# A change to a kernel

A Trainium2 kernel in Tile. Each change is traced through the code before it is run; then its result is given, and at the end why.

## The inputs

From the reference program:

~~~python
D_MODEL = 2048
BATCH = 1
SEQ = 256
DEPTH = 1
GRID_W = 64
CTX_LEN = 256
EPS = 1e-6
N_MOD = 6
ATTN_WIDTH = D_MODEL // 2
ATTN_HEAD_DIM = 64
ATTN_VDIM = 2 * ATTN_HEAD_DIM
ATTN_HEADS = ATTN_WIDTH // ATTN_VDIM
ATTN_QK = ATTN_HEADS * 2 * ATTN_HEAD_DIM
Q_BLOCK = 128
ROPE_BASE = 10000.0
REC_WIDTH = D_MODEL // 2
REC_KDIM = 128
REC_VDIM = 128
REC_HEADS = REC_WIDTH // REC_VDIM
REC_K = REC_HEADS * REC_KDIM
REC_CHUNK = 64
FFN_DIM = 256 * ((8 * D_MODEL // 3 + 255) // 256)
CONV_W = 3
IN_SPLITS = (ATTN_QK, ATTN_WIDTH, REC_K, REC_K, REC_WIDTH,
             ATTN_QK, REC_K, REC_WIDTH, D_MODEL, D_MODEL)
CTX_KV_WIDTH = ATTN_QK + ATTN_WIDTH + 2 * REC_K + REC_WIDTH
IN_WIDTH = CTX_KV_WIDTH + ATTN_QK + REC_K + REC_WIDTH + 2 * D_MODEL
kernel_name = "hybrid_diffattn_hgrn2_convffn_dit"
_first_inputs = setup_inputs
_narrow_inputs = setup_inputs
~~~

The reference program's inputs, by name, type and shape:

~~~text
x: float32 [1, 256, 2048]
c: float32 [1, 2048]
ctx: float32 [1, 256, 2048]
c_ctx: float32 [2048]
w_mod: float32 [1, 2048, 12288]
b_mod: float32 [1, 12288]
norm1_w: float32 [1, 2048]
w_in: float32 [1, 2048, 12288]
lam_q1: float32 [1, 64]
lam_k1: float32 [1, 64]
lam_q2: float32 [1, 64]
lam_k2: float32 [1, 64]
subln_w: float32 [1, 128]
rec_lb: float32 [2, 2, 1024]
rec_gnorm_w: float32 [1, 1024]
w_branch_attn: float32 [1, 1024, 2048]
w_branch_rec: float32 [1, 1024, 2048]
w_out: float32 [1, 2048, 2048]
norm2_w: float32 [1, 2048]
w_up: float32 [1, 2048, 11264]
conv_w: float32 [1, 3, 11264]
conv_b: float32 [1, 11264]
w_down: float32 [1, 5632, 2048]
final_norm_w: float32 [2048]
~~~

## The kernel

This version passes the check below. Parts that the changes do not touch are left out, as marked.

~~~python
from contextlib import ExitStack
import concourse.bass as bass
import concourse.tile as tile
from concourse import mybir
from concourse.masks import make_identity
from concourse._compat import with_exitstack
F32 = mybir.dt.float32
F32R = mybir.dt.float32r
U32 = mybir.dt.uint32
AF = mybir.ActivationFunctionType
ALU = mybir.AluOpType
AX = mybir.AxisListType
PSUM = bass.MemoryType.PSUM
P = 128
D = 2048
T = 256
KT = D // P
EPS = 1e-6
FT = 44
LAM_INIT = 0.8 - 0.6 * 1.0
AK, AV, RFF, RFB, RI, AQ, RQ, RG, GA, GR = 0, 8, 16, 24, 32, 40, 48, 56, 64, 80
GROUP0 = [AK, AV, AK + 1, AV + 1, RFF, RFB, RI]
NB = 10
C1 = 3
BG_ATT0 = 0.5
BG_ATT, BG_REC, BG_MRG = 0.7, 0.1, 0.6
LEVELS = [1, 2, 4, 8, 16, 32, 64, 128]
_COLS = {}
_n = 0
for _name, _w in (("bmod", 96), ("n1w", 16), ("n2w", 16), ("fnw", 16), ("cw", 264), ("cb", 88), ("subw", 1),
                  ("gw", 8), ("lb", 32)):
    _COLS[_name] = (_n, _w)
    _n += _w
NCST = _n
@with_exitstack
def body(ctx, tc, cst_d, sel_d, cb_d, ccol_d, wn_d, xT_d, xc_d, lam_d, rope_d, mask_d, wm_d, wg0_d, win_d, wba_d,
         wbr_d, wout_d, wu0_d, wup_d, wdn_d, out_d):
    nc = tc.nc
    act, dve, pool, pe, dma = nc.scalar, nc.vector, nc.gpsimd, nc.tensor, nc.sync
    cpool = ctx.enter_context(tc.tile_pool(name="cpool", bufs=1))
    stg = ctx.enter_context(tc.tile_pool(name="stg", bufs=1))
    big = ctx.enter_context(tc.tile_pool(name="big", bufs=1))
    acc = ctx.enter_context(tc.tile_pool(name="acc", bufs=3, space=PSUM))
    cst = cpool.tile([P, NCST], F32, name="cst")
    def col(name, i=0, n=1):
        o, w = _COLS[name]
        return cst[:, o + i:o + i + n]
    ident = cpool.tile([P, P], F32, name="ident")
    make_identity(nc, ident)
    ones = cpool.tile([P, P], F32, name="ones")
    pool.memset(ones, 1.0)
    epst = cpool.tile([P, 1], F32, name="epst")
    pool.memset(epst, EPS)
    def stage(src, n):
        raw = stg.tile([P, 1024], F32, tag="raw", name="raw", bufs=4)
        dma.dma_start(raw[:, :n], src)
        hi = stg.tile([P, 1024], F32R, tag="whi", name="whi", bufs=3)
        lo = stg.tile([P, 1024], F32R, tag="wlo", name="wlo", bufs=3)
        with tc.high_priority(offset=400):
            act.copy(hi[:, :n], raw[:, :n])
            dve.tensor_sub(lo[:, :n], raw[:, :n], hi[:, :n].bitcast(F32))
        return hi, lo
    def mm3(ps, wh, wl, xh, xl, first, last):
        pe.matmul(ps, wh, xh, start=first, stop=False)
        pe.matmul(ps, wh, xl, start=False, stop=False)
        pe.matmul(ps, wl, xh, start=False, stop=last)
    flows = []
    bg_rate = [0.0, 0.0]
    depth = [2]
    bgf = [None]
    held, age = [], [2]
    def background_end(least=0):
        while held and held[0][0] >= least:
            _, raw, c_, dst = held.pop(0)
            dve.scalar_tensor_tensor(raw, raw, 1.0, c_, op0=ALU.mult, op1=ALU.mult, accum_out=dst)
    def tick(n):
        for item in held:
# ... lines 78 to 91 left out
    def start(gen):
        flows.append([gen, 0])
        tick(0)
    def drain():
        while flows:
            tick(1)
    def gemm(ps, units, xs):
        k = 0
        for src, n in units:
            hi, lo = stage(src, n)
            for i in range(n // P):
                mm3(ps, hi[:, i * P:(i + 1) * P], lo[:, i * P:(i + 1) * P], xs[k][:, 0], xs[k][:, 1], k == 0,
                    k == len(xs) - 1)
                k += 1
            tick(2)
        assert k == len(xs)
    def gemm2_unit(ps, src, n, xs, k):
        hi, lo = stage(src, n)
        for i in range(n // P):
            c_ = slice(i * P, (i + 1) * P)
            pe.matmul(ps, hi[:, c_], xs[k][:, :, :T], start=k == 0, stop=False)
            pe.matmul(ps[:, :T], lo[:, c_], xs[k][:, 0, :T], start=False, stop=k == len(xs) - 1)
            k += 1
        tick(1)
        return k
    def gemm2(tiles_, xs):
        ks = [0] * len(tiles_)
        for u in range(len(tiles_[0][1])):
            for i, (ps, units) in enumerate(tiles_):
                ks[i] = gemm2_unit(ps, *units[u], xs, ks[i])
        assert all(k == len(xs) for k in ks)
    def fold(dst, ps):
        act.copy(dst, ps[:, :T])
        dve.tensor_add(dst, dst, ps[:, T:])
    modv = cpool.tile([P, 96], F32, name="modv")
    modp = cpool.tile([P, 64, 2], F32, name="modp")
    sel = cpool.tile([P, 2], F32, name="sel")
    hx = [None] * KT
    xpair = [big.tile([P, 2, 512], F32, tag="x1", name=f"xp{i}", bufs=4) for i in range(4)]
    xraw = [xpair[k // 2][:, k % 2] for k in range(8)]
    xraw += [big.tile([P, 512], F32, tag="ar", name=f"xraw{k}", bufs=16) for k in range(8, KT)]
    g0raw = {}
    with ExitStack() as es:
        st = es.enter_context(tc.tile_pool(name="st", bufs=1))
        sps = es.enter_context(tc.tile_pool(name="sps", bufs=1, space=PSUM))
        def bank(name):
            return sps.tile([P, 512], F32, tag="b", name=name, bufs=5)
        ccol = st.tile([P, 2, KT], F32, name="ccol")
        dma.dma_start(ccol, ccol_d)
        csg = st.tile([P, 2, KT], F32, name="csg")
        act.activation(csg, ccol, AF.Sigmoid)
        cz = st.tile([P, KT, 32], F32, name="cz")
        pool.memset(cz, 0.0)
        for v in range(2):
            dve.tensor_mul(cz[:, :, v], ccol[:, v], csg[:, v])
        nraw = {}
        def mm(*args, **kw):
            tc.keep_in_program_order(pe.matmul(*args, **kw))
        def nat_load(q):
            for i in range(4):
                r = st.tile([P, 4, 256], F32, tag="nraw", name="nraw", bufs=NB)
                dma.dma_start(r, wn_d[q, i])
                nraw[q, i] = r
        def nat(q):
            nb = bank("nat")
            for k in range(KT):
                g = k % 4
                mm(nb[32 * g:32 * g + 32, :256], cz[:, k], nraw[q, k // 4][:, k % 4], start=k < 4, stop=k >= KT - 4)
            ns = st.tile([P, 256], F32, tag="ns", name="ns", bufs=2)
            act.copy(ns, nb[:, :256])
            return nb, ns
        def nat_sum(nb, ns):
            for i in range(2):
                mm(nb[:, 256 + 2 * i:258 + 2 * i], ns[:, i * P:(i + 1) * P], sel, start=True, stop=True)
        w1 = st.tile([P, KT, 2], F32, name="w1")
        sh = st.tile([P, KT, 2], F32, name="sh")
        b1 = st.tile([P, KT], F32, name="b1")
        def make_h(k, nb, pin=lambda ins: ins):
            pin(dve.tensor_scalar(w1[:, k], nb[:, 256:258], b1[:, k:k + 1], col("n1w", k), op0=ALU.add,
                                  op1=ALU.mult))
            dve.tensor_scalar(sh[:, k], nb[:, 258:260], col("bmod", k), None, op0=ALU.add)
            hx[k] = big.tile([P, 2, 512], F32R, tag="h", name=f"h{k}", bufs=16)
            hf = st.tile([P, 512], F32, tag="hf", name="hf", bufs=2)
            for v in range(2):
                c_ = slice(v * 256, (v + 1) * 256)
                act.activation(hx[k][:, 0, c_], xraw[k][:, c_], AF.Identity, scale=w1[:, k, v:v + 1],
                               bias=sh[:, k, v:v + 1])
                dve.tensor_scalar(hf[:, c_], xraw[k][:, c_], w1[:, k, v:v + 1], sh[:, k, v:v + 1], op0=ALU.mult,
                                  op1=ALU.add)
            dve.tensor_sub(hx[k][:, 1], hf, hx[k][:, 0].bitcast(F32))
        def k_step(k, tiles_):
            hi, lo = staged[k]
            for i in tiles_:
                c_ = slice(i * P, (i + 1) * P)
                mm(g0[i], hi[:, c_], hx[k][:, 0], start=k == 0, stop=False)
                mm(g0[i], lo[:, c_], hx[k][:, 0], start=False, stop=False)
                mm(g0[i], hi[:, c_], hx[k][:, 1], start=False, stop=k == KT - 1)
        wraw, staged = {}, {}
        def w_load(k):
            wraw[k] = stg.tile([P, 1024], F32, tag="raw", name="raw", bufs=4)
            dma.dma_start(wraw[k][:, :896], wg0_d[k])
        def w_split(k, pin=lambda ins: ins):
            hi = stg.tile([P, 1024], F32R, tag="whi", name="whi", bufs=3)
            lo = stg.tile([P, 1024], F32R, tag="wlo", name="wlo", bufs=3)
            act.copy(hi[:, :896], wraw[k][:, :896])
            pin(dve.tensor_sub(lo[:, :896], wraw[k][:, :896], hi[:, :896].bitcast(F32)))
            staged[k] = hi, lo
        warm0 = st.tile([P, 1], F32, name="warm0")
        act.activation(warm0, epst, AF.Sqrt)
        ssq = bank("ssq")
        for k in range(0, KT, 2):
            sq = big.tile([P, 2, 512], F32, tag="h", name="sq", bufs=16)
            last = k == KT - 2
            if k < 8:
                dma.dma_start(xpair[k // 2], xc_d[:, k:k + 2])
                act.activation(sq, xpair[k // 2], AF.Square)
            else:
                if k == 8:
                    dma.dma_start(sel, sel_d)
                for i in range(2):
                    dma.dma_start(xraw[k + i], xc_d[:, k + i])
                act.activation(sq[:, 0], xraw[k], AF.Square)
                dve.tensor_mul(sq[:, 1], xraw[k + 1], xraw[k + 1])
            if not last:
                dve.tensor_add(sq[:, 0], sq[:, 0], sq[:, 1])
            for i in range(1 + last):
                pe.matmul(ssq, ones, sq[:, i], start=k == 0, stop=last and i == 1)
        nat_load(0)
        w_load(0)
        dma.dma_start(cst, cst_d)
        rstd = st.tile([P, 512], F32, name="rstd")
        act.activation(rstd, ssq, AF.Sqrt, bias=epst, scale=1.0 / D)
        tc.keep_in_program_order(dve.reciprocal(rstd, rstd))
        def scale_x(k):
            if k < KT:
                tc.keep_in_program_order(dve.tensor_mul(xraw[k], xraw[k], rstd))
        scale_x(0)
        g0 = [acc.tile([P, 512], F32, tag="acc", name="acc") for _ in range(3)]
        g0 += [bank("g0") for _ in range(4)]
        for q in range(KT + 1):
            if q + 1 < KT:
                nat_load(q + 1)
                w_load(q + 1)
            if q > 1:
                w_split(q - 1)
            if q == 0:
                tc.keep_in_program_order(dve.tensor_scalar_add(b1, col("bmod", 16, KT), 1.0))
                w_split(0, tc.keep_in_program_order)
            n0, n1 = {1: (3, 4), 2: (2, 4)}.get(q, (0, C1))
            if q > 0:
                k_step(q - 1, range(n0))
            if q < KT:
                nb, ns = nat(q)
            if q > 0:
                k_step(q - 1, range(n0, n1))
            if q < KT:
                with tc.high_priority(offset=600):
                    nat_sum(nb, ns)
                    make_h(q, nb, *([tc.keep_in_program_order] if q == 0 else []))
                if q == 0:
                    scale_x(1)
                scale_x(q + 2)
            if q > 0:
                k_step(q - 1, range(n1, 7))
        g0sb = []
        for i in range(7):
            r = big.tile([P, 512], F32, tag="ar", name=f"g0sb{i}", bufs=16)
            if i % 2:
                dve.tensor_copy(r, g0[i])
            else:
                act.copy(r, g0[i])
            g0raw[GROUP0[i]] = r
        cb = [big.tile([P, 1024], F32, tag="x1", name=f"cb{i}", bufs=4) for i in range(2)]
        sg = big.tile([P, 1024], F32, tag="x1", name="sg", bufs=4)
        for i in range(2):
            dma.dma_start(cb[i], cb_d[:, i * 1024:(i + 1) * 1024])
            tc.keep_in_program_order(act.activation(sg, cb[i], AF.Sigmoid))
            tc.keep_in_program_order(dve.tensor_mul(cb[i], cb[i], sg))
    def in_units(t):
        return [(win_d[t, 0], 1024), (win_d[t, 1], 1024)]
    def in_tile(t):
        if t in g0raw:
            return g0raw[t]
        ps = acc.tile([P, 512], F32, tag="acc", name="acc")
        if t < AQ:
            gemm(ps, in_units(t), hx)
            return ps
        gemm2([(ps, in_units(t))], hx)
        return ps
    def in_tile_early(t):
        ps = in_tile(t)
        r = big.tile([P, 512], F32, tag="ar", name=f"early{t}", bufs=16)
        act.copy(r, ps)
        g0raw[t] = r
    def gates(j, dst):
        for i, base in enumerate((GA, GR)):
            ps = in_tile(base + j)
            fold(dst[:, i], ps)
            act.activation(dst[:, i], dst[:, i], AF.Sigmoid)
        return [dst[:, 0], dst[:, 1]]
    bg = [(t, half) for half in range(2) for t in range(32, 96)]
    with ExitStack() as esa:
        bg_rate[0] = BG_ATT
        lane = [True]
        def background(n):
            for _ in range(n):
                if bg:
                    t, half = bg.pop(0)
                    if lane[0]:
                        raw = big.tile([P, 1024], F32, tag="x1", name="bgraw", bufs=4)
                    else:
                        raw = stg.tile([P, 1024], F32, tag="raw", name="raw", bufs=4)
                    dma.dma_start(raw, wm_d[t - 32, half])
                    held.append([0, raw, cb[half], modp[:, t - 32, half:half + 1]])
        bgf[0] = background
        att = []
        with ExitStack() as es:
            at = es.enter_context(tc.tile_pool(name="at", bufs=1))
            aps = es.enter_context(tc.tile_pool(name="aps", bufs=1, space=PSUM))
            rope = at.tile([P, 2, T], F32, name="rope")
            dma.dma_start(rope, rope_d)
            ls = at.tile([P, 6], F32, name="ls")
            lj = at.tile([P, 64], F32, name="lj")
            lamt = at.tile([P, 256], F32, name="lamt")
# ... lines 316 to 323 left out
            subw = at.tile([P, 1], F32, name="subw")
            dve.tensor_scalar_mul(subw, col("subw"), 1.0 - LAM_INIT)
            shuf = [(i + 16) % 32 for i in range(32)]
            def rope_apply(out, src):
                rot = at.tile([P, T], F32, tag="rot", name="rot", bufs=2)
                dve.stream_shuffle(rot, src, shuf)
                t1 = at.tile([P, T], F32, tag="t1", name="t1", bufs=2)
                pool.tensor_tensor(t1, src, rope[:, 0, :], ALU.mult)
                pool.tensor_tensor(rot, rot, rope[:, 1, :], ALU.mult)
                dve.tensor_add(out, t1, rot)
            def head(h, kT, vr, qT):
                yield 3
                aT = at.tile([P, 2, 4, T], F32R, tag="aT", name="aT", bufs=1)
                prob = []
                def scores(m):
                    z = at.tile([P, 8], F32, tag="z", name="z", bufs=4)
                    pp = []
                    S = aps.tile([P, 2, 512], F32, tag="S", name="S")
                    c_ = slice(m * P, (m + 1) * P)
                    for i, (a, b) in enumerate(((0, 0), (0, 1), (1, 0))):
                        for c in range(2):
                            r_ = slice(64 * c, 64 * c + 64)
                            ins = pe.matmul(S[:, c], qT[r_, a, c_], kT[r_, b], start=i == 0, stop=i == 2)
                            if i or c:
                                tc.keep_in_program_order(ins)
                    dve.reduce_max(z[:, 0:2], S, axis=AX.X)
                    dve.tensor_scalar_mul(z[:, 2:4], z[:, 0:2], -0.125)
                    for c in range(2):
                        p = at.tile([P, 512], F32, tag="p", name="p", bufs=4)
                        act.activation(p, S[:, c], AF.Exp, bias=z[:, 2 + c:3 + c], scale=0.125,
                                       accum_out=z[:, 4 + c:5 + c])
                        pp.append(p)
                    dve.reciprocal(z[:, 6:8], z[:, 4:6])
                    dve.tensor_mul(z[:, 7:8], z[:, 7:8], nlam)
                    dve.tensor_scalar(pp[1], pp[1], z[:, 7:8], None, op0=ALU.mult)
                    dve.scalar_tensor_tensor(pp[0], pp[0], z[:, 6:7], pp[1], op0=ALU.mult, op1=ALU.add)
                    prob.append(pp[0])
                def turn(m):
                    tp = aps.tile([P, 4, P], F32, tag="tp", name="tp", bufs=2)
                    for i in range(4):
                        pe.transpose(tp[:, i], prob[m][:, i * P:(i + 1) * P], ident)
                    c_ = slice(m * P, (m + 1) * P)
                    act.copy(aT[:, 0, :, c_], tp)
                    dve.tensor_sub(aT[:, 1, :, c_], tp, aT[:, 0, :, c_].bitcast(F32))
                scores(0)
                yield 2
                scores(1)
                yield 2
                tp = aps.tile([P, 4, P], F32, tag="tp", name="tp", bufs=2)
                for i in range(4):
                    pe.transpose(tp[:, i], vr[:, i * P:(i + 1) * P], ident)
                vn = at.tile([P, 2, 4, P], F32R, tag="vn", name="vn", bufs=1)
                act.copy(vn[:, 0], tp)
                dve.tensor_sub(vn[:, 1], tp, vn[:, 0].bitcast(F32))
                yield 2
# ... lines 379 to 382 left out
                ops = aps.tile([P, 2, T], F32, tag="o", name="ops")
                for i in range(4):
                    mm3(ops[:, 0], vn[:, 0, i], vn[:, 1, i], aT[:, 0, i], aT[:, 1, i], i == 0, i == 3)
                o = at.tile([P, T], F32, tag="o", name="o", bufs=2)
                act.copy(o, ops[:, 0])
                osq = at.tile([P, T], F32, tag="osq", name="osq")
                act.activation(osq, ops[:, 0], AF.Square)
                yield 2
                pe.matmul(ops[:, 1], ones, osq, start=True, stop=True)
                rs = at.tile([P, 2, T], F32, tag="rs", name="rs")
                act.activation(rs[:, 0], ops[:, 1], AF.Sqrt, bias=epst, scale=1.0 / P)
                dve.reciprocal(rs[:, 1], rs[:, 0])
                dve.scalar_tensor_tensor(o, o, subw, rs[:, 1], op0=ALU.mult, op1=ALU.mult)
                a = big.tile([P, 2, T], F32R, tag="ar", name=f"att{h}", bufs=16)
                act.copy(a[:, 0], o)
                dve.tensor_sub(a[:, 1], o, a[:, 0].bitcast(F32))
                att.append(a)
            for h in range(8):
                bg_rate[0] = BG_ATT0 if h < 2 else BG_ATT
                ks = in_tile(AK + h)
                kf = at.tile([P, 512], F32, tag="kf", name="kf")
                act.copy(kf[:, 256:], ks[:, 256:])
                kr = at.tile([P, T], F32, tag="qkr", name="kr", bufs=2)
                act.copy(kr, ks[:, :256])
                rope_apply(kf[:, :256], kr)
                kT = at.tile([P, 2, 512], F32R, tag="kT", name="kT", bufs=2)
                act.copy(kT[:, 0], kf)
                dve.tensor_sub(kT[:, 1], kf, kT[:, 0].bitcast(F32))
                vs = in_tile(AV + h)
                if AV + h in g0raw:
                    vr = vs
                else:
                    vr = big.tile([P, 512], F32, tag="ar", name="vr", bufs=16)
                    act.copy(vr, vs)
                qs = in_tile(AQ + h)
                qr = at.tile([P, T], F32, tag="qkr", name="qr", bufs=2)
                fold(qr, qs)
                rope_apply(qr, qr)
                qT = at.tile([P, 2, T], F32R, tag="qT", name="qT", bufs=2)
                act.copy(qT[:, 0], qr)
                dve.tensor_sub(qT[:, 1], qr, qT[:, 0].bitcast(F32))
                start(head(h, kT, vr, qT))
# ... lines 425 to 428 left out
        background_end()
        lane[0], age[0] = False, 8
        rraw = [big.tile([P, 4, T], F32, tag="x1", name=f"rraw{i}", bufs=4) for i in range(2)]
        rrstd = cpool.tile([P, T], F32, name="rrstd")
        with ExitStack() as es:
            rt = es.enter_context(tc.tile_pool(name="rt", bufs=1))
            rps = es.enter_context(tc.tile_pool(name="rps", bufs=1, space=PSUM))
            masks = rt.tile([P, 7, P], F32, name="masks")
            dma.dma_start(masks, mask_d)
            onet = ones[:, 0:1].broadcast_to([P, T])
            sqacc = rt.tile([P, T], F32, name="sqacc")
            sqlast = rt.tile([P, T], F32, name="sqlast")
            lb = rt.tile([P, 8, 16], F32, name="lb")
# ... lines 442 to 447 left out
            dve.tensor_add(lb[:, 3], lb[:, 1], lb[:, 2])
            dve.reciprocal(lb[:, 4], lb[:, 3])
            dve.tensor_mul(lb[:, 5], lb[:, 1], lb[:, 4])
            dve.tensor_scalar(lb[:, 6], lb[:, 5], -1.0, 1.0, op0=ALU.mult, op1=ALU.add)
            PLs, PCs = [], []
            for i in range(2):
                t_ = rt.tile([P, 3, T + 1], F32, name=f"PL{i}")
                pool.memset(t_[:, :, 0:1], 0.0)
                PLs.append(t_)
                t_ = rt.tile([P, 2, T + 1], F32, name=f"PC{i}")
                pool.memset(t_[:, :, 0:1], 0.0)
                PCs.append(t_)
            def head(h, kkq, kc, PL, PC, vr):
                q = kkq[:, 2]
                KQ = rt.tile([P, 2, 2, T], F32, tag="KQ", name="KQ")
                act.activation(KQ[:, 0, 0], PC[:, 0, 1:], AF.Exp, bias=PC[:, 0, T:T + 1], scale=-1.0)
                act.activation(KQ[:, 0, 1], PC[:, 1, 0:T], AF.Exp)
                act.activation(KQ[:, 1, 0], PL[:, 1, 1:], AF.Exp)
                act.activation(KQ[:, 1, 1], PL[:, 0, 0:T], AF.Exp, bias=PL[:, 0, T:T + 1], scale=-1.0)
                dve.tensor_mul(KQ[:, 0], KQ[:, 0], kc)
                ksum = rt.tile([P, T], F32, tag="sq", name="ksum")
                pool.tensor_tensor(ksum, kkq[:, 0], kkq[:, 1], ALU.add)
                pool.tensor_tensor(KQ[:, 1], KQ[:, 1], kkq[:, 2:3].broadcast_to([P, 2, T]), ALU.mult)
                flat = PL.rearrange("p d t -> p (d t)")
                W = T + 1
                AL = flat[:, W + 1:W + 1 + 2 * T]
                AR = flat[:, 0:2 * W + 2].rearrange("p (d t) -> p d t", d=2)[:, :, 0:T]
                def level(li):
# ... lines 476 to 481 left out
                    E = big.tile([P, 2, T], F32, tag="ar", name="E", bufs=16)
                    Ev = E.rearrange("p d (n w c) -> p d n w c", w=2, c=c)
                    Lm = kkq[:, 0::2].rearrange("p d (n w c) -> p d n w c", w=2, c=c)[:, :, :, 0]
                    Rm = kkq[:, 1:3].rearrange("p d (n w c) -> p d n w c", w=2, c=c)[:, :, :, 1]
                    eng = pool if li in (3, 5) else dve
                    eng.tensor_tensor(Ev[:, :, :, 0], rl, Lv, ALU.subtract)
                    eng.tensor_tensor(Ev[:, :, :, 1], Rv, rr, ALU.subtract)
                    act.activation(E, E, AF.Exp)
                    eng = pool if li in (2, 4) else dve
                    eng.tensor_tensor(Ev[:, :, :, 0], Ev[:, :, :, 0], Lm, ALU.mult)
                    eng.tensor_tensor(Ev[:, :, :, 1], Ev[:, :, :, 1], Rm, ALU.mult)
                    return E
                yield 1
                tp = rps.tile([P, 4, P], F32, tag="aux", name="tp", bufs=2)
                for i in range(4):
                    pe.transpose(tp[:, i], vr[:, i * P:(i + 1) * P], ident)
                vn = rt.tile([P, 4, P], F32, tag="vn", name="vn", bufs=2)
                act.copy(vn, tp)
                E7 = level(7)
                yield 2 if h in (0, 1, 7) else 1
                kt_ = rps.tile([P, 4, P], F32, tag="aux", name="ktp", bufs=2)
                for i in range(4):
                    pe.transpose(kt_[:, i], KQ[:, 0, i // 2, (i % 2) * P:(i % 2 + 1) * P], ident)
                kn = big.tile([P, 4, P], F32, tag="ar", name="kn", bufs=16)
                act.copy(kn, kt_)
                E = level(0)
                yield 1
                dc = rps.tile([P, 4, P], F32, tag="aux", name="dc", bufs=2)
                pe.matmul(dc[:, 1], E7[:, 0, 0:P], E7[:, 1, P:], start=True, stop=True)
                pe.matmul(dc[:, 2], E7[:, 0, P:], E7[:, 1, 0:P], start=True, stop=True)
                for m in range(2):
                    pe.matmul(dc[:, 3 * m], ksum[:, m * P:(m + 1) * P], q[:, m * P:(m + 1) * P], start=True, stop=True)
                S4 = rt.tile([P, 4, P], F32, tag="S4", name="S4")
                act.copy(S4, dc)
                yield 1
                sp = rps.tile([P, 4, P], F32, tag="aux", name="stp", bufs=2)
                for d in range(2):
                    for i in range(2):
                        pe.matmul(sp[:, d], kn[:, 2 * d + i], vn[:, 2 + i], start=i == 0, stop=i == 1)
                stn = rt.tile([P, 2, P], F32, tag="stn", name="stn", bufs=2)
                act.copy(stn, sp[:, 0:2])
                for li in range(7):
                    En = level(li + 1) if li < 6 else None
                    yield 1
                    lvp = rps.tile([P, 2, P], F32, tag="lv", name="lv", bufs=3)
                    for m in range(2):
                        pe.matmul(lvp[:, m], E[:, 0, m * P:(m + 1) * P], E[:, 1, m * P:(m + 1) * P],
                                  start=True, stop=True)
                    for m in range(2):
                        dve.copy_predicated(out=S4[:, 3 * m], mask=masks[:, li].bitcast(U32), data=lvp[:, m])
                    E = En
                yield 2
                op = rps.tile([P, 4, P], F32, tag="aux", name="op", bufs=2)
                o2 = op[:, 0:2].rearrange("p a b -> p (a b)")
                pe.matmul(o2, stn[:, 0], KQ[:, 1, 0], start=True, stop=False)
                pe.matmul(o2, stn[:, 1], KQ[:, 1, 1], start=False, stop=False)
                pe.matmul(o2, vn[:, 0], S4[:, 0:2].rearrange("p a b -> p (a b)"), start=False, stop=False)
                pe.matmul(o2, vn[:, 1], S4[:, 2:4].rearrange("p a b -> p (a b)"), start=False, stop=True)
                oo = rraw[h // 4][:, h % 4]
                act.copy(oo, o2)
                if h == 7:
                    act.activation(sqlast, o2, AF.Square)
                elif h == 0:
                    pool.tensor_tensor(sqacc, oo, oo, ALU.mult)
                else:
                    sq = rt.tile([P, T], F32, tag="sq", name="sq")
                    pool.tensor_tensor(sq, oo, oo, ALU.mult)
                    pool.tensor_tensor(sqacc, sqacc, sq, ALU.add)
            background(max(0, len(bg) - 64))
            background_end()
            g01 = big.tile([P, 2, 2, T], F32, tag="x1", name="g01", bufs=4)
            depth[0] = 1
            bg_rate[0] = BG_REC
            for h in range(8):
                PL, PC = PLs[h % 2], PCs[h % 2]
                kkq = rt.tile([P, 3, T], F32, tag="kkq", name="kkq", bufs=2)
                kc = rt.tile([P, 2, T], F32, tag="kc", name="kc")
                fq = rt.tile([P, 9, T], F32, tag="f", name="fq")
                f = fq[:, 1:5].rearrange("p (d a) t -> p d (a t)", d=2)
                g = fq[:, 5:9].rearrange("p (d a) t -> p d (a t)", d=2)
                for d in range(2):
                    fs = in_tile((RFF, RFB)[d] + h)
                    act.copy(f[:, d], fs)
                rqs = in_tile(RQ + h)
                fold(kkq[:, 2], rqs)
                act.copy(fq[:, 0], kkq[:, 2])
                act.activation(fq[:, 0:5], fq[:, 0:5], AF.Sigmoid)
                dve.tensor_mul(kkq[:, 2], kkq[:, 2], fq[:, 0])
                for d in range(2):
                    i_ = d * 8 + h
                    dve.tensor_scalar(f[:, d], f[:, d], lb[:, 6, i_:i_ + 1], lb[:, 5, i_:i_ + 1], op0=ALU.mult,
                                      op1=ALU.add)
                pool.tensor_scalar(kkq[:, 0:2], f[:, :, 0:T], -1.0, 1.0, op0=ALU.mult, op1=ALU.add)
                pool.tensor_scalar(kc, f[:, :, T:], -1.0, 1.0, op0=ALU.mult, op1=ALU.add)
                dve.tensor_scalar(g, f, 2.0 ** -62, None, op0=ALU.max)
                dve.tensor_scalar(f, f, 2.0 ** 62, 1.0, op0=ALU.mult, op1=ALU.min)
                act.activation(fq[:, 1:9], fq[:, 1:9], AF.Ln)
                dve.tensor_add(g, g, f)
                for d, dst in ((1, PL[:, 0]), (0, PL[:, 1]), (1, PL[:, 2])):
                    dve.tensor_tensor_scan(dst[:, 1:], onet, g[:, d, 0:T], 0.0, op0=ALU.mult, op1=ALU.add)
                for d in range(2):
                    dve.tensor_tensor_scan(PC[:, d, 1:], onet, g[:, d, T:], 0.0, op0=ALU.mult, op1=ALU.add)
                ri = in_tile(RI + h)
                if RI + h in g0raw:
                    vr = ri
                else:
                    vr = big.tile([P, 512], F32, tag="ar", name="vr", bufs=16)
                    act.copy(vr, ri)
                start(head(h, kkq, kc, PL, PC, vr))
                if h == 0:
                    pre = [gates(j, g01[:, j]) for j in range(2)]
            rg8 = rt.tile([P, 9, T], F32, tag="f", name="rgs")
            rgs = [rg8[:, 4 * i:4 * i + 4] for i in range(2)]
            for h in range(8):
                ps = in_tile(RG + h)
                s = rgs[h // 4][:, h % 4]
                t_ = rt.tile([P, T], F32, tag="rg", name="rg")
                fold(t_, ps)
                act.activation(s, t_, AF.Sigmoid)
                pool.tensor_tensor(s, t_, s, ALU.mult)
            drain()
            sp = rps.tile([P, 4, P], F32, tag="aux", name="sp", bufs=2)
            s2 = sp[:, 0:2].rearrange("p a b -> p (a b)")
            pe.matmul(s2, ones, sqacc, start=True, stop=False)
            pe.matmul(s2, ones, sqlast, start=False, stop=True)
            act.activation(rrstd, s2, AF.Sqrt, bias=epst, scale=1.0 / 1024)
            dve.reciprocal(rrstd, rrstd)
            rec = []
            for h in range(8):
                s = rgs[h // 4][:, h % 4]
                dve.scalar_tensor_tensor(s, rraw[h // 4][:, h % 4], col("gw", h), s, op0=ALU.mult, op1=ALU.mult)
                r = big.tile([P, 2, T], F32R, tag="ar", name=f"rec{h}", bufs=16)
                act.copy(r[:, 0], s)
                dve.tensor_sub(r[:, 1], s, r[:, 0].bitcast(F32))
                rec.append(r)
    et = ctx.enter_context(tc.tile_pool(name="et", bufs=1))
    mps = ctx.enter_context(tc.tile_pool(name="mps", bufs=1, space=PSUM))
    def acc5():
        return mps.tile([P, 512], F32, tag="m", name="macc", bufs=4)
    x1 = []
    def residual_load(i):
        t_ = big.tile([P, 4, T], F32, tag="x1", name=f"x1_{i}", bufs=4)
        dma.dma_start(t_, xT_d[:, 4 * i:4 * i + 4])
        x1.append(t_)
    def mod_sum(a, b):
        dve.tensor_add(modv[:, a:b], modp[:, a - 32:b - 32, 0], modp[:, a - 32:b - 32, 1])
        dve.tensor_add(modv[:, a:b], modv[:, a:b], col("bmod", a, b - a))
    background_end()
    lane[0], age[0] = True, 3
    bg_rate[0] = BG_MRG
    y = []
    for j in range(KT):
# ... lines 634 to 641 left out
        if j + 2 < KT:
            pre.append(gates(j + 2, et.tile([P, 2, T], F32, tag="gate", name="gate", bufs=3)))
        pa = acc5()
        gemm2([(pa, [(wba_d[j], 1024)])], att)
        t1 = et.tile([P, T], F32, tag="e2", name="t1", bufs=4)
# ... lines 647 to 651 left out
        t2 = et.tile([P, T], F32, tag="e2", name="t2", bufs=4)
# ... lines 653 to 655 left out
        yy = et.tile([P, 2, T], F32R, tag="y", name=f"y{j}", bufs=16)
        act.copy(yy[:, 0], t2)
        dve.tensor_sub(yy[:, 1], t2, yy[:, 0].bitcast(F32))
        y.append(yy)
    warm = et.tile([P, 1], F32, name="warm")
    tc.keep_in_program_order(act.activation(warm, epst, AF.Sqrt))
    def residual(j, ps, gcol, sqs):
        xj = x1[j // 4][:, j % 4]
        for n in range(2):
            dve.scalar_tensor_tensor(xj, ps[:, n * T:(n + 1) * T], modv[:, gcol + j:gcol + j + 1], xj, op0=ALU.mult,
                                     op1=ALU.add)
        if j == 0:
            act.activation(sqs, xj, AF.Square)
            return sqs
        sq = et.tile([P, T], F32, tag="e1", name="sq", bufs=2)
        if j < KT - 1:
            act.activation(sq, xj, AF.Square)
            pool.tensor_tensor(sqs, sqs, sq, ALU.add)
        else:
            dve.tensor_mul(sq, xj, xj)
        return sq
    def stat(name, sqs, sq):
        ss = mps.tile([P, T], F32, tag="ss", name=name)
        pe.matmul(ss, ones, sqs, start=True, stop=False)
        pe.matmul(ss, ones, sq, start=False, stop=True)
        return ss
    bg_rate[0] = 0.0
    mod_sum(32, 96)
    w2 = cpool.tile([P, KT], F32, name="w2")
    dve.scalar_tensor_tensor(w2, modv[:, 64:80], 1.0, col("n2w", 0, 16), op0=ALU.add, op1=ALU.mult)
    sqs = et.tile([P, T], F32, tag="sqs", name="sqs2")
    xw = []
    def unscaled(k):
        xk = x1[k // 4][:, k % 4]
        w_ = big.tile([P, 2, T + 2], F32R, tag="h", name=f"xw{k}", bufs=16)
        wh, wl = w_[:, 0], w_[:, 1]
        act.activation(wh[:, :T], xk, AF.Identity, scale=w2[:, k:k + 1])
        act.copy(wh[:, T:], modv[:, 48 + k:49 + k].broadcast_to([P, 2]))
        dve.scalar_tensor_tensor(wl[:, :T], xk, w2[:, k:k + 1], wh[:, :T].bitcast(F32), op0=ALU.mult,
                                 op1=ALU.subtract)
        dve.tensor_sub(wl[:, T:], modv[:, 48 + k:49 + k].broadcast_to([P, 2]), wh[:, T:].bitcast(F32))
        xw.append((wh, wl))
    for j in range(KT):
# ... lines 699 to 704 left out
        ps = pair[j % 2][0]
        sq = residual(j, ps, 32, sqs)
        if j >= 10:
            for k in range(len(xw), min(j, 3 * (j - 9))):
# ... lines 709 to 711 left out
    first = [acc.tile([P, 512], F32, tag="acc", name="acc") for _ in range(3)] + [acc5()]
    for k in range(0, KT, 2):
        hi, lo = stage(wu0_d[k // 2], 1024)
# ... lines 715 to 719 left out
    rs2 = et.tile([P, T], F32, tag="rs2", name="rs2")
    act.activation(rs2, ssq2, AF.Sqrt, bias=epst, scale=1.0 / D)
    dve.reciprocal(rs2, rs2)
    h2 = []
    for k in range(KT):
        t2 = et.tile([P, T], F32, tag="e2", name="t2", bufs=4)
        dve.scalar_tensor_tensor(t2, x1[k // 4][:, k % 4], w2[:, k:k + 1], rs2, op0=ALU.mult, op1=ALU.mult)
        hk = big.tile([P, 2, T], F32R, tag="ar", name=f"h2_{k}", bufs=16)
# ... lines 728 to 732 left out
    for j in range(FT):
        cs = []
        for s in range(2):
# ... lines 736 to 746 left out
            t_ = et.tile([P, T], F32, tag="e2", name="t_", bufs=4)
            if j < 2:
                bcol = et.tile([P, 1], F32, tag="bcol", name="bcol", bufs=2)
# ... lines 750 to 754 left out
            u = et.tile([P, T], F32, tag=f"u{s}", name="u", bufs=2)
# ... lines 756 to 760 left out
        sg = et.tile([P, T], F32, tag="e1", name="sg", bufs=2)
# ... lines 762 to 764 left out
        if j < 32:
            if j % 2 == 0:
                fp = big.tile([P, 2, 2, T], F32R, tag="h", name=f"f{j}", bufs=16)
            fj = fp[:, j % 2]
        else:
            fj = et.tile([P, 2, T], F32R, tag="y", name=f"f{j}", bufs=16)
# ... lines 771 to 773 left out
    sqs = et.tile([P, T], F32, tag="sqs", name="sqs3")
# ... lines 775 to 779 left out
        sq = residual(j, ps, 80, sqs)
        xj = x1[j // 4][:, j % 4]
        pool.tensor_scalar(xj, xj, col("fnw", j), None, op0=ALU.mult)
    s3 = [acc.tile([P, 512], F32, tag="acc", name="s3") for _ in range(2)]
    for part in (sqs, sq):
        for m in range(2):
            pe.matmul(s3[m][:, 0:1], part[:, m * P:(m + 1) * P], ones[:, 0:1], start=part is sqs, stop=part is sq)
    r3 = et.tile([P, 2], F32, tag="r3", name="r3")
# ... lines 788 to 790 left out
    rs3 = acc.tile([P, 512], F32, tag="acc", name="rs3")
    for m in range(2):
        dg = et.tile([P, P], F32, tag="e2", name="dg", bufs=4)
        dve.tensor_scalar(dg, ident, r3[:, m:m + 1], None, op0=ALU.mult)
        pe.matmul(rs3[:, m * P:(m + 1) * P], ones, dg, start=True, stop=True)
    rs3c = et.tile([P, T], F32, tag="rs2", name="rs3c")
    act.copy(rs3c, rs3[:, :T])
    def finish(eng, i, rs):
        xi = x1[i // 2][:, 2 * (i % 2):2 * (i % 2) + 2]
        tc.keep_in_program_order(eng.tensor_tensor(xi, xi, rs[:, None, :T].broadcast_to([P, 2, T]), ALU.mult))
        tc.keep_in_program_order(dma.dma_start(out_d[:, 2 * i:2 * i + 2], xi))
# ... lines 802 to 807 left out
_INS = ["cst", "sel", "cb", "ccol", "wn", "xT", "xc", "lam", "rope", "mask", "wm", "wg0", "win", "wba", "wbr", "wout", "wu0", "wup", "wdn"]
def _layout(np, x, c, ctx, c_ctx, w_mod, b_mod, norm1_w, w_in, lam_q1, lam_k1, lam_q2, lam_k2, subln_w, rec_lb,
            rec_gnorm_w, w_branch_attn, w_branch_rec, w_out, norm2_w, w_up, conv_w, conv_b, w_down, final_norm_w):
    A = {k: np.ascontiguousarray(np.asarray(v)) for k, v in locals().items() if k != "np"}
    def vec(v):
        return v.reshape(-1, P).T
    def tiles(w):
        k, n = w.shape
        return np.ascontiguousarray(w.reshape(k // P, P, n // P, P).transpose(2, 1, 0, 3)).reshape(n // P, P, k)
    def halves(w):
        t = tiles(w)
        return np.ascontiguousarray(t.reshape(t.shape[0], P, 2, 1024).transpose(0, 2, 1, 3))
# ... lines 820 to 826 left out
    ccol = np.stack([A["c"][0], A["c_ctx"]]).reshape(2, KT, P).transpose(2, 0, 1)
# ... lines 828 to 832 left out
    def tok(a):
        return a[0].T.reshape(KT, P, T).transpose(1, 0, 2)
# ... lines 835 to 845 left out
    g0 = np.concatenate([wi[:, g * P:(g + 1) * P] for g in GROUP0], axis=1).reshape(KT, P, 7 * P)
# ... lines 847 to 855 left out
def kernel(**inputs):
# ... lines 857 to 862 left out
    for name in _INS:
        a = arrays[name]
        feed[f"in_{name}"] = a
        args.append(nc.dram_tensor(f"in_{name}", a.shape, mybir.dt.from_np(a.dtype), kind="ExternalInput").ap())
    args.append(nc.dram_tensor("out_0", (P, KT, T), F32, kind="ExternalOutput").ap())
# ... lines 868 to 873 left out
~~~

## The check

Each version is built for the chip and then run in the instruction-level simulator with its race detector on. The run must end, and the outputs must be finite and agree with the reference within bounds. A version can fail by a data race, a semaphore race, a deadlock, NaN or inf, wrong values, a read of memory that it has not written, or a refusal by the build. The simulator fills memory that was never written with NaN and refuses most reads of bytes that still belong to an earlier tile. Tile gives a tile its slot at its first write; tiles of one tag take their slots in the order in which the code first writes them, while other ready work may be reordered; a deadlock over slots is found when the kernel is built. The race detector takes semaphore waits and drains, with what follows from them, as order. Queue order serves between TensorE's matmuls and transposes, except in the row-tile case below; on another engine it does not order a compute instruction's write after an earlier compute instruction's read, whatever the distance. It also counts as data races, when nothing orders them, two engines on one PSUM bank and 32-partition quadrant, reads included; two matmuls from different row tiles of one tiling mode into one bank and quadrant; and two Pool instructions in which different Q7 cores both read or both write the same 16 partitions, the cores being counted from each operand's start partition. A wait on an engine's compute instruction covers its earlier compute instructions. Most reads of SBUF or PSUM bytes last written under another tensor's name are refused, padding included.

## Change 1, to the kernel above

~~~diff
--- before.py
+++ after.py
@@ -139,7 +139,7 @@
         ccol = st.tile([P, 2, KT], F32, name="ccol")
         dma.dma_start(ccol, ccol_d)
         csg = st.tile([P, 2, KT], F32, name="csg")
-        act.activation(csg, ccol, AF.Sigmoid)
+        tc.keep_in_program_order(act.activation(csg, ccol, AF.Sigmoid))
         cz = st.tile([P, KT, 32], F32, name="cz")
         pool.memset(cz, 0.0)
         for v in range(2):
@@ -152,10 +152,12 @@
                 r = st.tile([P, 4, 256], F32, tag="nraw", name="nraw", bufs=NB)
                 dma.dma_start(r, wn_d[q, i])
                 nraw[q, i] = r
-        def nat(q):
+        def nat(q, between=lambda: None):
             nb = bank("nat")
             for k in range(KT):
                 g = k % 4
+                if k == KT // 2:
+                    between()
                 mm(nb[32 * g:32 * g + 32, :256], cz[:, k], nraw[q, k // 4][:, k % 4], start=k < 4, stop=k >= KT - 4)
             ns = st.tile([P, 256], F32, tag="ns", name="ns", bufs=2)
             act.copy(ns, nb[:, :256])
@@ -166,7 +168,8 @@
         w1 = st.tile([P, KT, 2], F32, name="w1")
         sh = st.tile([P, KT, 2], F32, name="sh")
         b1 = st.tile([P, KT], F32, name="b1")
-        def make_h(k, nb, pin=lambda ins: ins):
+        def make_h(k, nb, first=False):
+            pin = tc.keep_in_program_order if first else lambda ins: ins
             pin(dve.tensor_scalar(w1[:, k], nb[:, 256:258], b1[:, k:k + 1], col("n1w", k), op0=ALU.add,
                                   op1=ALU.mult))
             dve.tensor_scalar(sh[:, k], nb[:, 258:260], col("bmod", k), None, op0=ALU.add)
@@ -176,16 +179,19 @@
                 c_ = slice(v * 256, (v + 1) * 256)
                 act.activation(hx[k][:, 0, c_], xraw[k][:, c_], AF.Identity, scale=w1[:, k, v:v + 1],
                                bias=sh[:, k, v:v + 1])
-                dve.tensor_scalar(hf[:, c_], xraw[k][:, c_], w1[:, k, v:v + 1], sh[:, k, v:v + 1], op0=ALU.mult,
-                                  op1=ALU.add)
-            dve.tensor_sub(hx[k][:, 1], hf, hx[k][:, 0].bitcast(F32))
+                pin(dve.tensor_scalar(hf[:, c_], xraw[k][:, c_], w1[:, k, v:v + 1], sh[:, k, v:v + 1], op0=ALU.mult,
+                                      op1=ALU.add))
+            if first:
+                w_split(0, pin)
+            pin(dve.tensor_sub(hx[k][:, 1], hf, hx[k][:, 0].bitcast(F32)))
         def k_step(k, tiles_):
             hi, lo = staged[k]
-            for i in tiles_:
-                c_ = slice(i * P, (i + 1) * P)
-                mm(g0[i], hi[:, c_], hx[k][:, 0], start=k == 0, stop=False)
-                mm(g0[i], lo[:, c_], hx[k][:, 0], start=False, stop=False)
-                mm(g0[i], hi[:, c_], hx[k][:, 1], start=False, stop=k == KT - 1)
+            three = [(hi, 0), (lo, 0), (hi, 1)]
+            for n, i in [(n, i) for n in range(3) for i in tiles_] if k == 0 else [(n, i) for i in tiles_
+                                                                                   for n in range(3)]:
+                w_, part = three[n]
+                mm(g0[i], w_[:, i * P:(i + 1) * P], hx[k][:, part], start=k == 0 and n == 0,
+                   stop=k == KT - 1 and n == 2)
         wraw, staged = {}, {}
         def w_load(k):
             wraw[k] = stg.tile([P, 1024], F32, tag="raw", name="raw", bufs=4)
@@ -197,35 +203,47 @@
             pin(dve.tensor_sub(lo[:, :896], wraw[k][:, :896], hi[:, :896].bitcast(F32)))
             staged[k] = hi, lo
         warm0 = st.tile([P, 1], F32, name="warm0")
-        act.activation(warm0, epst, AF.Sqrt)
-        ssq = bank("ssq")
+        tc.keep_in_program_order(act.activation(warm0, epst, AF.Sqrt))
+        total, parts = None, []
         for k in range(0, KT, 2):
             sq = big.tile([P, 2, 512], F32, tag="h", name="sq", bufs=16)
-            last = k == KT - 2
             if k < 8:
                 dma.dma_start(xpair[k // 2], xc_d[:, k:k + 2])
-                act.activation(sq, xpair[k // 2], AF.Square)
+                tc.keep_in_program_order(act.activation(sq, xpair[k // 2], AF.Square))
             else:
                 if k == 8:
                     dma.dma_start(sel, sel_d)
                 for i in range(2):
                     dma.dma_start(xraw[k + i], xc_d[:, k + i])
-                act.activation(sq[:, 0], xraw[k], AF.Square)
-                dve.tensor_mul(sq[:, 1], xraw[k + 1], xraw[k + 1])
-            if not last:
-                dve.tensor_add(sq[:, 0], sq[:, 0], sq[:, 1])
-            for i in range(1 + last):
-                pe.matmul(ssq, ones, sq[:, i], start=k == 0, stop=last and i == 1)
+                    tc.keep_in_program_order(act.activation(sq[:, i], xraw[k + i], AF.Square))
+            if k == KT - 2:
+                parts = [total, sq[:, 0], sq[:, 1]]
+                continue
+            dve.tensor_add(sq[:, 0], sq[:, 0], sq[:, 1])
+            if total is not None:
+                dve.tensor_add(sq[:, 0], sq[:, 0], total)
+            total = sq[:, 0]
         nat_load(0)
         w_load(0)
         dma.dma_start(cst, cst_d)
+        ssq, bc = bank("ssq"), bank("bc")
+        for m in range(4):
+            for i, part in enumerate(parts):
+                mm(ssq[:, m:m + 1], part[:, m * P:(m + 1) * P], ones[:, 0:1], start=i == 0, stop=i == 2)
+        r4 = st.tile([P, 4], F32, name="r4")
+        act.activation(r4, ssq[:, 0:4], AF.Sqrt, bias=epst, scale=1.0 / D)
+        tc.keep_in_program_order(dve.reciprocal(r4, r4))
         rstd = st.tile([P, 512], F32, name="rstd")
-        act.activation(rstd, ssq, AF.Sqrt, bias=epst, scale=1.0 / D)
-        tc.keep_in_program_order(dve.reciprocal(rstd, rstd))
+        def spread():
+            dg = st.tile([P, 512], F32, tag="hf", name="dg", bufs=2)
+            for m in range(4):
+                c_ = slice(m * P, (m + 1) * P)
+                tc.keep_in_program_order(dve.tensor_scalar(dg[:, c_], ident, r4[:, m:m + 1], None, op0=ALU.mult))
+                mm(bc[:, c_], ones, dg[:, c_], start=True, stop=True)
+            act.copy(rstd, bc)
         def scale_x(k):
             if k < KT:
                 tc.keep_in_program_order(dve.tensor_mul(xraw[k], xraw[k], rstd))
-        scale_x(0)
         g0 = [acc.tile([P, 512], F32, tag="acc", name="acc") for _ in range(3)]
         g0 += [bank("g0") for _ in range(4)]
         for q in range(KT + 1):
@@ -235,19 +253,19 @@
             if q > 1:
                 w_split(q - 1)
             if q == 0:
+                scale_x(0)
                 tc.keep_in_program_order(dve.tensor_scalar_add(b1, col("bmod", 16, KT), 1.0))
-                w_split(0, tc.keep_in_program_order)
-            n0, n1 = {1: (3, 4), 2: (2, 4)}.get(q, (0, C1))
+            n0, n1 = {1: (5, 6), 2: (2, 4)}.get(q, (0, C1))
             if q > 0:
                 k_step(q - 1, range(n0))
             if q < KT:
-                nb, ns = nat(q)
+                nb, ns = nat(q, *([spread] if q == 0 else []))
             if q > 0:
                 k_step(q - 1, range(n0, n1))
             if q < KT:
                 with tc.high_priority(offset=600):
                     nat_sum(nb, ns)
-                    make_h(q, nb, *([tc.keep_in_program_order] if q == 0 else []))
+                    make_h(q, nb, q == 0)
                 if q == 0:
                     scale_x(1)
                 scale_x(q + 2)
~~~

### Trace

1. The hunks in order.
 - `csg` activation is pinned in program order on ACT.
 - `nat` takes a `between` callback, called at `k == KT // 2`, that is k = 8.
 - `make_h` takes `first`; for q = 0 its DVE work is pinned and `w_split(0, pin)` is called inside it.
 - `k_step` runs pass by pass for k = 0 and tile by tile otherwise.
 - The sum of squares is folded on DVE into `total`; `parts` holds three [128, 512] operands; `ssq` is now four columns [128, 1]; a new bank `bc`, new `r4` and new `dg` (tag `hf`) appear; `rstd` is written by `act.copy(rstd, bc)` inside `spread()`.
 - `scale_x(0)` leaves its place after the `rstd` lines and goes into `if q == 0:` in the loop; `w_split(0, ...)` leaves that branch; `{1: (3, 4)}` becomes `{1: (5, 6)}`; `nat(q, spread)` is called for q = 0.

2. The sum of squares. Trip k = 0: `sq[:, 0] += sq[:, 1]`, and `total` becomes that half. Trip k = 2: the same, then `+ total`. Trip k = 12 leaves `total` holding channel blocks 0 to 13. Trip k = 14 sets `parts = [total, sq[:, 0], sq[:, 1]]` and goes on. Both halves of the last `sq` are written by the two pinned Square activations. Every block is counted once.

3. The column matmuls. `mm(ssq[:, m:m + 1], part[:, m * P:(m + 1) * P], ones[:, 0:1], ...)` gives part.T @ ones, a sum over the 128 channels per token, with tokens on partitions. Do four groups in one bank spoil each other's accumulation? The Trainium skill, in PSUM, says a starting matmul clears the written bits of the whole 2 KiB bank but not its data. Here m is the outer loop, so group m has all three matmuls done before group m + 1 starts; columns already finished keep their data. `r4` reads only columns 0 to 3, all written. This closes.

4. The spread. `dg[:, c_] = ident * r4[:, m]` is a diagonal block, and `ones.T @ dg` puts r4[t, m] on every partition in column t of block m. `bc` gets 4 × 128 = 512 fp32, one full bank, all written before `act.copy(rstd, bc)`. The arithmetic is the right reciprocal root. `dg` is [128, 512] F32, the same size as `hf`, with 2 slots; `dg` comes first and the two following `hf` tiles find slots as the earlier readers finish.

5. Who writes `rstd` before its first read? After the change the only writer is `act.copy(rstd, bc)`, inside `def spread()`. The definition itself emits nothing. `spread` is passed only at `nb, ns = nat(q, *([spread] if q == 0 else []))` and runs at `between()` in the k = 8 trip of `nat(0)`.

6. The reader: `tc.keep_in_program_order(dve.tensor_mul(xraw[k], xraw[k], rstd))` in `scale_x`. Trip q = 0 by hand, in the code's order:
 - `nat_load(1)`, `w_load(1)`;
 - `if q > 1` is skipped;
 - `if q == 0: scale_x(0)`, which emits xraw[0] = xraw[0] * rstd;
 - `tensor_scalar_add(b1, ...)`;
 - `n0, n1 = (0, C1)`; no `k_step`;
 - `nat(0, spread)`: eight matmuls, then `dg`, `bc`, `act.copy(rstd, bc)`, then eight more.
 So the multiply of block 0 is emitted before any write of `rstd`.

7. Could tracing still put the copy first? Dependencies are taken from the code's order: a read followed later by a write is a write after a read, so the copy is to wait for the multiply, not the reverse. The multiply is also pinned on DVE ahead of the four `dg` operations, and `bc` and the copy depend on those. The copy cannot precede it on any schedule. Nor does an earlier line fill the bytes: the removed lines `act.activation(rstd, ssq, AF.Sqrt, ...)` and `dve.reciprocal(rstd, rstd)` were the only other writers, and `r4` is a separate tile. `rstd` has no written bytes at that point, and a tile gets its slot only at its first write. The read is of memory never written under that name.

8. What it would spread to: `make_h(0)` uses `xraw[0]`, so `hx[0]` would take the NaN fill into all seven `g0` tiles. That comes after the read itself. Later calls, `scale_x(1)` and `scale_x(2)`, follow `nat(0)` and read a written `rstd`.

9. Banks, for completeness. Tag `b` has 5 slots. First writes run ssq, nat0, bc, g0[3], g0[4] (from `k_step(0, range(5))`), nat1, g0[5], g0[6], nat2. nat1 takes ssq's slot after the `r4` activation; g0[5] and g0[6] take those of bc and nat0, whose readers (`rstd` copy, `make_h(0)`) do not wait for later banks. nat2 takes nat1's slot after `make_h(1)`. With `acc` at 3, the total is 8 banks. No cycle appears.

10. `k_step(0)`: each i starts its own bank at n = 0 and adds at n = 1, 2; ranges 0–4, 5, 6 cover seven tiles. `staged[0]` is set by `w_split(0, pin)` in `make_h(0)`, before q = 1 reads it. `w_split` is a closure defined before that call is made. `bc` matmuls between those of `nat` go to another bank, and the `nat` matmuls keep all 128 contraction rows, so they differ only in column tile.

11. Weighing. Steps 2 to 4, 9 and 10 hold. Step 7 is certain on every schedule and is met at the first scaling of x: `scale_x(0)` reads `rstd` ahead of its only writer. The forecast is a refused read of never-written memory; NaN in `hx[0]` would be only its consequence.

Verdict before the run: it reads memory that it has not written, or goes out of bounds (chance of passing: 3 in 100).

### Result

The version read memory that it had not written, or went out of bounds.

~~~text
RuntimeError: Attempt to read data for sbuf tensor rstd_185 (id: 46) accessed memory that's uninitialized
~~~

## Trying a fix

Step 7 found this fault: `rstd_185` (id: 46) in the message is the `rstd` tile, read by `scale_x(0)` before its only writer. The multiply must follow the copy and precede `make_h(0)`; the end of `spread` supplies both and keeps its vector-engine pin.

~~~diff
--- before.py
+++ after.py
@@ -242,4 +242,5 @@
                 mm(bc[:, c_], ones, dg[:, c_], start=True, stop=True)
             act.copy(rstd, bc)
+            scale_x(0)
         def scale_x(k):
             if k < KT:
@@ -254,5 +255,4 @@
                 w_split(q - 1)
             if q == 0:
-                scale_x(0)
                 tc.keep_in_program_order(dve.tensor_scalar_add(b1, col("bmod", 16, KT), 1.0))
             n0, n1 = {1: (5, 6), 2: (2, 4)}.get(q, (0, C1))
~~~

The multiply of block 0 now depends on the full copy of `bc` and is emitted before `make_h(0)` reads `xraw[0]`; `scale_x` is defined before `spread` is called. No tile is added. The pinned order becomes `b1`, four `dg` writes, multiply, `w1`, and none waits on a later one. The five slots of tag `b` are unchanged. The remaining risk is a second fault that the early stop hid. Chance of passing: 88 in 100.

The patched version passed the check.

The run confirms that the multiply behind the copy cures the fault, and no second fault showed; the patched version was not run on a chip. The patch adds no order beyond the one needed and gives up no part of the change. A new `q == 0` branch directly after `nat(q, ...)`, ahead of `make_h`, would be another place for the multiply.

## Why change 1 failed

Tile takes dependencies from the order of the code, so a read waits only for writes already emitted. Before the change, the activation and `dve.reciprocal(rstd, rstd)` stood above `scale_x(0)` and protected it.

A chip would be harmed too (not run): block 0 of x would be multiplied by whatever those SBUF bytes held, and `make_h(0)` carries that through `hx[0]` into all seven `g0` tiles.

The trace in hindsight. The forecast was right, and by the real cause. Steps 5 to 7 decided it. Recounted: three `parts` of 14, 1 and 1 channel blocks give 16; four blocks of 128 columns fill `bc`; five `b` slots plus three `acc` make 8 banks; the ranges 0–4, 5 and 6 cover seven tiles. One detail of step 1 is false: it says that for q = 0 the DVE work of `make_h` is pinned, but the `dve.tensor_scalar` that writes `sh[:, k]` has no pin. Nothing in the forecast rests on it. No deciding step rested on left-out lines.

To carry over. When a tile's write is moved into a callback or nested function, find where that function is called and check that every reader that needs the written value is emitted after the write in that call, since Tile orders a read only behind writes that the code has already made.
